# A change to a kernel

A Trainium2 kernel in raw Bass. Each change is traced through the code before it is run; then its result is given, and at the end why.

## The inputs

From the reference program:

~~~python
D_MODEL = 1024
BATCH = 1
SEQ = 512
DEPTH = 2
N_MIXERS = 4
D_FF = 2816
NORM_EPS = 1e-6
N_SUBLAYERS = 3
N_ADA = 3 * N_SUBLAYERS
POOL_WINDOWS = (2, 4, 8, 16)
POOL_GROUP = D_MODEL // len(POOL_WINDOWS)
POOL_MAX_W = max(POOL_WINDOWS)
FOX_HEADS = 16
FOX_HEAD_DIM = D_MODEL // FOX_HEADS
FOX_BLOCK = 128
S5_GROUP = 16
S5_GROUPS = D_MODEL // S5_GROUP
S5_STATE = 64
S5_DT_MIN = 1e-3
S5_DT_MAX = 1e-1
CONV_WIDTH = 3
LAYERS_PER_MIXER = tuple(len(range(m, DEPTH, N_MIXERS)) for m in range(N_MIXERS))
HEAD_DIM = 64
A_HEADS = 8
B_HEADS = 4
DILATED_CONFIGS = ((128, 1), (512, 4), (2048, 16))
MAX_WINDOW = 2048
Q_BLOCK = 128
A_WIDTH = A_HEADS * HEAD_DIM
B_QK_WIDTH = B_HEADS * 2 * HEAD_DIM
B_V_WIDTH = B_HEADS * 2 * HEAD_DIM
ATTN_IN = 3 * A_WIDTH + 2 * B_QK_WIDTH + B_V_WIDTH
ATTN_OUT = A_WIDTH + B_V_WIDTH
ATTN_SPLITS = (A_WIDTH, 2 * A_WIDTH, 3 * A_WIDTH, 3 * A_WIDTH + B_QK_WIDTH, 3 * A_WIDTH + 2 * B_QK_WIDTH)
LRU_WIDTH = D_MODEL
LRU_BLOCKS = 8
def setup_inputs(seed=0):
    out = dict(first_inputs(seed))
    for name, value in second_inputs(seed + 1).items():
        if name != "x":
            out[name + "_2"] = value
    return out
def setup_inputs(seed=0):
    import zlib
    import numpy as np
    out = dict(_drawn_inputs(seed))
    spreads = {}
    factors = {'norm_g': 3.893,
     'pool_scale': 3.228,
     'fox_q_gain': 8.0,
     'fox_k_gain': 8.0,
     'attn_norm_2': 3.626,
     'a_q_norm_2': 32.708,
     'a_k_norm_2': 40.372,
     'b_q_norm_2': 7.292,
     'b_k_norm_2': 7.352,
     'b_sub_norm_2': 157.857,
     'b_lam_q1_2': 32.448,
     'b_lam_k1_2': 200.0,
     'rec_norm_2': 20.439,
     'rec_conv_b_2': 13.783,
     'rec_gate_a_b_2': 58.646,
     'rec_gate_x_b_2': 57.278,
     'ffn_norm_2': 18.45,
     'ffn_conv_b_2': 31.924}
    for name, (base, spread) in spreads.items():
        noise = np.random.default_rng([zlib.crc32(name.encode()), seed]).standard_normal(out[name].shape)
        drawn = base * np.exp(spread * noise) if base else spread * noise
        out[name] = __import__('jax').numpy.asarray(drawn.astype(out[name].dtype))
    for name, factor in factors.items():
        out[name] = (out[name] * factor).astype(out[name].dtype)
    return out
~~~

## The kernel

This version passes the check below. Parts that the changes do not touch are left out, as marked.

~~~python
from contextlib import ExitStack, nullcontext
import numpy as np
import concourse.bass as bass
from concourse import mybir
F32, F32R, BF16, I32 = mybir.dt.float32, mybir.dt.float32r, mybir.dt.bfloat16, mybir.dt.int32
ALU = mybir.AluOpType
ACT = mybir.ActivationFunctionType
S, D, KT = 512, 1024, 8
DFF, FFN2 = 2816, 3072
NSUB = 6
ADA = 3 * D
EPS = 1e-6
RING = 4
# ... lines 14 to 28 left out
SUM_SLOT = 3
HALF = S // 2
STAT = 256
FULL_TILES = {"start": 4, "ffn": 2, "poolmix": 0, "project": 1}
# ... lines 33 to 47 left out
def tail_signals(nt, full):
    order = [(t, None) for t in range(full)] + [(t, h) for h in range(2) for t in range(full, 4)]
# ... lines 50 to 57 left out
def x_parts(nm):
    full = 4 + nm["full"]
    return [(k, None) for k in range(full)] + [(k, h) for h in range(2) for k in range(full, KT)]
# ... lines 61 to 63 left out
def make_plan(upto=None):
    seq = [("start", {})]
    for s in range(NSUB):
# ... lines 67 to 69 left out
        elif s == 4:
# ... lines 71 to 85 left out
    for i, (kind, f) in enumerate(seq):
        normed = i + 1 < len(seq) and seq[i + 1][0] == "norm"
        full = FULL_TILES[kind] if normed else 4
        st = dict(f, kind=kind, full=full, **at)
        plan.append(st)
        add = dict.fromkeys(at, 0)
        if kind == "start":
            add.update(g=2, x=6)
        elif kind == "norm":
            st["full"] = plan[-2]["full"]
# ... lines 96 to 98 left out
        elif kind == "ffn":
# ... lines 100 to 106 left out
            if full < 4:
                add["x"] += 4 - full
                add["td"] = tail_signals(nt, full)[2]
        elif kind == "poolmix":
            add.update(c=2, g=4, x=10)
        elif kind == "attproj":
            add.update(c=24 + f["fox"], g=6, q=4)
        elif kind == "attend":
            add.update(g=1, a=HEADS, o=KT - 1)
        elif kind == "project":
            add.update(c=8, g=2, x=9, td=tail_signals(8, full)[2])
        elif kind == "rec":
            add.update(c=8 + 2 + 8, g=2 + 4 + 2, o=KT)
        elif kind == "finish":
# ... lines 121 to 123 left out
    for st, after in zip(plan, plan[1:] + [None]):
        st["next"] = after if after is not None and after["kind"] == "norm" else None
# ... lines 126 to 128 left out
def build(nc, A, out, upto=None):
    plan, NCH = make_plan(upto)
    ctx = ExitStack()
    with ctx:
# ... lines 133 to 151 left out
        with ExitStack() as temps:
            WK = sb("WK", [128, 4, S], F32, temps)
# ... lines 154 to 206 left out
        def gelu_at(i):
            return acc_tiles[:, 8:12, :] if i == 0 else WK[:, :, :]
# ... lines 209 to 230 left out
        xt_done, x_ready, sq_ready, sq_added, sq_used, mean_ready = (sem(n) for n in (
            "xt_done", "x_ready", "sq_ready", "sq_added", "sq_used", "mean_ready"))
# ... lines 233 to 262 left out
        def x_count(nm, i):
            return nm["x"] - (6 if nm["full"] == 4 else 10 - nm["full"]) + i + 1 - (i > 3)
# ... lines 265 to 272 left out
            return par[:, c:c + n]
        def attn_scales(fox):
            return [0, 0, 1, 1] if fox else [2, 3, 4, 5]
        def qk_dst(fox, i):
            if fox:
                return (QB if i < 2 else KB)[:, 4 * (i % 2):4 * (i % 2) + 4, :]
            return (QB if i % 2 == 0 else KB)[:, 4 * (i // 2):4 * (i // 2) + 4, :]
        block = ctx.enter_context(nc.Block())
        @block.sync
        def _(sp):
            sp.dma_start(par[:, :], A["params"][:, 0:NCOL]).then_inc(par_in, 16)
            sp.dma_start(ident[:, :], A["ident"]).then_inc(par_in, 16)
            sp.dma_start(maskf[:, :], A["mask"]).then_inc(par_in, 16)
            sp.dma_start(bones[:, :], A["bones"]).then_inc(par_in, 16)
            sp.dma_start(condb, A["params"][0:1, NCOL + NBAND:].broadcast_to((128, D))).then_inc(par_in, 16)
            sp.dma_start(XIN, A["x"].rearrange("b (a p) c -> p (b a) c", p=128)).then_inc(x_in, 16)
            def load(c, slot):
                sp.dma_start(raw[:, slot, :], A["stream"][c, :, :]).then_inc(raw_full[slot], 16)
            for m in range(16):
                if m >= 8:
# ... lines 293 to 300 stand in the diff
                with sp.Fori(1, rounds) as i:
                    for r in range(RING):
                        sp.wait_ge(lo_done, i * RING + (r + 1 - RING))
                        load(i * RING + r, r)
            for c in range(max(rounds, 1) * RING, NCH):
                sp.wait_ge(lo_done, c + 1 - RING)
                load(c, c % RING)
            rows = out[0].rearrange("(a p) c -> p a c", p=128)
            sp.wait_ge(out_rows, 1)
            sp.dma_start(rows[:, :, 0:512], XOUT[:, :, 0:512]).then_inc(out_done, 16)
            for a in range(4):
                sp.wait_ge(out_vec if a % 2 else out_act, a // 2 + 1)
                sp.dma_start(rows[:, a, 512:D], XOUT[:, a, 512:D]).then_inc(out_done, 16)
            sp.wait_ge(out_done, 80)
        @block.gpsimd
        def _(pl):
            steps = [0]
            def pool_link(ins):
                steps[0] += 1
# ... lines 320 to 325 stand in the diff
                    pl.wait_ge(ada_step, m + 1 - ADA_RING)
                pl.dma_start(ada_tiles[m % ADA_RING], A["stream"][NCH + s * NADA + j, :, :]).then_inc(ada_in[m % ADA_RING], 16)
            for st in plan:
                if st["kind"] == "attend":
                    if st["fox"]:
                        pl.wait_ge(cum_done, 1)
                        for qt in range(4):
                            pl.dma_start(negcum[:, SEG[qt]:SEG[qt + 1]], HT[0:HEADS, 0, 0:128 * (qt + 1)]).then_inc(cum_out, 16)
                        pl.wait_ge(cum_out, 64)
                    for i in range(PAIRS):
                        pair = st["a"] // 2 + i
                        if pair >= 2:
                            pl.wait_ge(s_ready, 8 * (pair - 1))
                        if i == 1:
                            pl.wait_ge(qk_done, 2 * st["q"])
                        for u in range(2):
                            h, slot = 2 * tile_of(st["fox"], i) + u, 2 * (pair % 2) + u
                            if st["fox"]:
                                pl.dma_start(TB[slot], negcum[h:h + 1, :].broadcast_to((128, SEG[4]))).then_inc(bias_in[slot], 16)
                            else:
                                table = h if h < 8 else 8 + (h - 8) // 2
                                pl.dma_start(TB[slot], A["alibi"][table, :, :]).then_inc(bias_in[slot], 16)
                        for u in range(2) if st["fox"] else ():
                            slot = 2 * (pair % 2) + u
                            pl.wait_ge(bias_in[slot], 16 * (i // 2 + 1))
                            for qt in range(4):
                                diagonal = TB[slot][:, SEG[qt + 1] - 128:SEG[qt + 1]]
                                ins = pl.tensor_tensor(diagonal, diagonal, maskf[:, :], ALU.add)
                            ins.then_inc(bias_masked, 1)
                        if not st["fox"] and i >= COMBINED:
                            k = i - COMBINED
                            v, y, t = pst[:, 0, :], RS[:, k % 2, :], pst[:, 1, :]
                            pl.wait_ge(sub_summed, 4 * k + 4)
                            pool_link(pl.tensor_scalar(v, SZ[:, k % 2, :], 1.0 / 128, EPS, ALU.mult, ALU.add))
                            pool_link(pl.tensor_scalar(y.bitcast(I32), v.bitcast(I32), -0.5, RSQRT_SEED, ALU.mult, ALU.add))
                            for step in range(3):
                                pool_link(pl.tensor_tensor(t, v, y, ALU.mult))
                                pool_link(pl.tensor_tensor(t, t, y, ALU.mult))
                                pool_link(pl.tensor_scalar(t, t, -0.5, 1.5, ALU.mult, ALU.add))
                                ins = pl.tensor_tensor(y, t, y, ALU.mult)
# ... lines 366 to 368 left out
                if st["kind"] == "rec":
                    for t in range(KT):
                        pl.wait_ge(rc_ready, t + 1)
                        if t >= 1:
                            pl.wait_ge(ix_done, 2 * t)
                        pl.tensor_tensor(lru_x, AH[:, t, :].bitcast(F32), AL[:, t, :].bitcast(F32), ALU.add)\
                            .then_inc(ix_done, 1)
                        pl.wait_ge(gates_done, 2 * t + 2)
                        pl.wait_ge(ix_done, 2 * t + 1)
                        pl.tensor_tensor(lru_i(t), lru_i(t), lru_x, ALU.mult).then_inc(ix_done, 1)
        @block.scalar
        def _(act):
# ... lines 381 to 388 left out
            def split_until(n):
                while at["split"] < min(n, NCH):
                    split(at["split"])
                    at["split"] += 1
# ... lines 393 to 404 left out
            def square(nm, k, h=None):
                i = x_parts(nm).index((k, h))
# ... lines 407 to 410 left out
                if i >= 4:
                    act.wait_ge(sq_added, nm["sa"] + i - 3)
                slot = (i - 1) % 3 if i >= 1 and k else SUM_SLOT
                F(WK[:, slot, cols(h)], X[:, k, cols(h)], ACT.Square).then_inc(sq_ready, 1)
# ... lines 415 to 429 left out
            def norm_head(nm):
                halved = range(4 + nm["full"], KT)
                split_until(nm["c"] + 1)
                for k in halved:
                    square(nm, k, 0)
                if nm["full"] == 0:
                    square(nm, 4, 1)
                    square(nm, 5, 1)
                seed(nm, 0)
                if nm["full"] == 1:
                    square(nm, 5, 1)
                split_until(nm["c"] + 2)
                h_hi(nm, 0)
                h_hi(nm, 1)
                square(nm, 6, 1)
                h_hi(nm, 2)
                h_hi(nm, 3)
                square(nm, 7, 1)
            def tilewise_tail(st, c, nt):
                nm = st["next"]
# ... lines 450 to 454 left out
                for t in range(st["full"]):
# ... lines 456 to 459 left out
                norm_head(nm)
# ... lines 461 to 475 left out
            def hidden_group(st, e, g, c_end, cv, j, dt, it):
# ... lines 477 to 479 left out
                else:
                    for t in range(4):
                        col = COL["ffnconv"] + ((st["conv"] * 12 + j) * 4 + t) * 4
                        if isinstance(it, int):
                            w2, b = par[:, col + 2:col + 3], par[:, col + 3:col + 4]
                        else:
                            w2 = par[:, bass.ds(it * 32 + (col + 2), 1)]
                            b = par[:, bass.ds(it * 32 + (col + 3), 1)]
                        F(WK[:, t, :], PS[g % 2][:, t, :], ACT.Identity, bias=b, scale=w2).then_inc(conv_base, 1)
                    act.wait_ge(bank_free, g + 1 + it * 2)
                    F(SG[:, :, :], WK[:, 0:2, :], ACT.Gelu_apprx_tanh).then_inc(gate_act, 1)
                if st["conv"] is None:
                    act.wait_ge(bank_free, g + 1 + it * 2)
                else:
                    act.wait_ge(prod, cv + 1 + it * 2)
                dst = AH[:, dt:dt + 2, :] if isinstance(dt, int) else AH[:, bass.ds(dt, 2), :]
                F(dst, PR[:, :, :], ACT.Copy).then_inc(act_hi, 1)
            for st in plan:
                kind, c, g = st["kind"], st["c"], st["g"]
# ... lines 499 to 504 stand in the diff
                            h_hi(st, j)
                    else:
                        for j in range(4, m - 1):
                            h_hi(st, j)
# ... lines 509 to 518 stand in the diff
                    e, cv, j = st["e"], st["cv"], 0
                    c_last = c + sum(4 * ng + nt for ng, nt in st["halves"])
                    for ng, nt in st["halves"]:
                        pairs = ng // 2
                        with act.Fori(0, pairs) as it:
                            for u in range(2):
                                base = at["split"]
                                for cc in range(base + 4 * u, base + 4 * u + 4):
                                    split(cc, it * 8)
                                hidden_group(st, e + u, g + u, c + 4 * (u + 1), cv + u, j + u,
                                             it * 4 + 2 * u, it)
                        at["split"] += 8 * pairs
                        e, cv, g, c, j = e + 2 * pairs, cv + 2 * pairs, g + 2 * pairs, c + 8 * pairs, j + 2 * pairs
                        if ng % 2:
                            split_until(c + 4 + RING)
                            hidden_group(st, e, g, c + 4, cv, j, 4 * pairs, 0)
                            e, cv, g, c, j = e + 1, cv + 1, g + 1, c + 4, j + 1
                        for half in range(2):
                            if half == 1 and c + nt // 2 == c_last:
                                tilewise_tail(st, c, nt)
                            else:
                                split_until(c + nt // 2 + RING)
                            c += nt // 2
                            g += 1
                elif kind == "poolmix":
# ... lines 544 to 550 stand in the diff
                elif kind == "project":
                    split_until(c + 4 + RING)
                    tilewise_tail(st, c + 4, 8)
                elif kind == "attproj":
                    def square_hi(idx, t):
                        act.wait_ge(qk_square, idx + 1)
                        F(SH[:, t, :], WK[:, t, :], ACT.Copy).then_inc(qk_hi, 1)
                    for i in range(4):
                        c_end = c + 4
                        if st["fox"] and i == 0:
                            split_until(c + 3 + RING)
                            act.wait_ge(f_neg, 1)
                            F(piece[0:HEADS, 512:1024], piece[0:HEADS, 0:512], ACT.Exp).then_inc(f_exp, 1)
                            c_end = c + 5
                        split_until(c_end + RING)
                        act.wait_ge(chunk_used, c_end)
                        dst = qk_dst(st["fox"], i)
                        q = st["q"] + i
                        for t in range(4):
                            F(dst[:, t, :], PS[g % 2][:, t, :], ACT.Copy).then_inc(act_step, 1)
                            if t == 0 and i > 0:
                                act.wait_ge(qk_done, 2 * q)
                            F(WK[:, t, :], PS[g % 2][:, t, :], ACT.Square).then_inc(qk_square, 1)
# ... lines 574 to 591 left out
                elif kind == "attend":
# ... lines 593 to 632 left out
                elif kind == "rec":
                    c0, g0 = c, g
                    def rec_base(t):
                        col = COL["recconv"] + t * 5
                        F(WK[:, t % 4, :], PS[(g0 + t // 4) % 2][:, t % 4, :], ACT.Identity, bias=par[:, col + 4:col + 5],
                          scale=par[:, col + 3:col + 4]).then_inc(rc_base, 1)
                    def rec_hi(t):
                        act.wait_ge(rc_conv, t + 1)
                        F(AH[:, t, :], WK[:, t % 4, :], ACT.Copy).then_inc(rc_hi, 1)
# ... lines 642 to 701 left out
                elif kind == "finish":
# ... lines 703 to 705 left out
                elif kind == "start":
                    for k in range(KT):
                        act.wait_ge(xt_done, k + 1)
                        F(X[:, k, :], PS[k // 4][:, k % 4, :], ACT.Copy).then_inc(x_ready if k % 4 < 3 else bank_free, 1)
                        if k:
                            square(st["next"], k - 1)
                    square(st["next"], KT - 1)
        @block.vector
        def _(dve):
# ... lines 715 to 724 left out
            def split_until(n):
                while at["split"] < min(n, NCH):
                    split(at["split"])
                    at["split"] += 1
# ... lines 729 to 753 left out
            link(nc.vector.tensor_tensor_reduce(WK[:, 0, 0:64], P("lam", 0, 64), P("lam", 64, 64), 1.0, 0.0,
                                                ALU.mult, ALU.add, lam[:, 0:1]))
            nc.vector.tensor_tensor_reduce(WK[:, 0, 64:128], P("lam", 128, 64), P("lam", 192, 64), 1.0, 0.0,
# ... lines 757 to 780 left out
            def ada0(k):
                for m in (2 * k, 2 * k + 1):
                    dve.wait_ge(ada0_in[m % 8], 16 * (m // 8 + 1))
                    ada_sum(ADA0[:, m % 8, :], 0, k if m % 2 else 8 + k).then_inc(ada0_step, 1)
            def ada0_done(k, n):
                dve.wait_ge(ada0_step, 2 * (k + n))
                scale = mod[:, 0, 8 + k:8 + k + n]
                link(TT(mod[:, 0, k:k + n], mod[:, 0, k:k + n], P("adab", k, n), ALU.add))
                link(TT(scale, scale, P("adab", 8 + k, n), ALU.add))
                link(STT(scale, scale, 1.0, P("ng", k, n), ALU.add, ALU.mult))
# ... lines 791 to 800 left out
            def add_square(nm, k, h=None):
                i = x_parts(nm).index((k, h))
                dve.wait_ge(sq_ready, nm["sq"] + i + 1)
                if i > 1:
                    dve.wait_ge(sq_added, nm["sa"] + i - 1)
                total = WK[:, SUM_SLOT, cols(h)]
                TT(total, total, WK[:, (i - 1) % 3, cols(h)], ALU.add).then_inc(sq_added, 1)
            def norm_mean(nm, h):
                dve.wait_ge(sq_used, norm_at(nm, h))
                a, ps = slice(2 * h, 2 * h + 2) if nm["n"] else slice(0, 4), PS[nm["g"] % 2]
                TS(st4[:, 0, a], ps[:, 2 + h, STAT + a.start:STAT + a.stop], 1.0 / D, EPS, ALU.mult, ALU.add)\
                    .then_inc(mean_ready, 1)
            def norm_root(nm, h):
                a = slice(2 * h, 2 * h + 2) if nm["n"] else slice(0, 4)
                v, y, t_ = st4[:, 0, a], st4[:, 1, a], st4[:, 2, a]
                dve.wait_ge(seed_ready, norm_at(nm, h))
                link(TT(t_, v, y, ALU.mult))
                link(STT(t_, t_, -0.5, y, ALU.mult, ALU.mult))
                STT(y, t_, 1.5, y, ALU.add, ALU.mult).then_inc(root_ready, 1)
            def h_scale(nm, j):
                (k, h), s = h_parts(nm)[j], nm["s"]
                gain = mod[:, s, 8 + k:9 + k] if s is not None else P(nm["gain"], nm["gcol"] + k)
                if j in (0, nm["m"]):
                    dve.wait_ge(rb_ready, norm_at(nm, h or 0))
                if j >= 2:
                    dve.wait_ge(h_ready, nm["h"] + j - 1)
                STT(part_of(HT[:, j % 2, :], h), part_of(X[:, k, :], h), gain, root_bank(PS[nm["g"] % 2], h),
                    ALU.mult, ALU.mult).then_inc(ht_done if j < len(h_parts(nm)) - 1 else bank_free, 1)
            def h_lo(nm, j):
                (k, h), s = h_parts(nm)[j], nm["s"]
                dve.wait_ge(hh_done, nm["h"] + j + 1)
                ht, hh, hl = HT[:, j % 2, cols(h)], HH[:, k, cols(h)].bitcast(F32), HL[:, k, cols(h)]
                if s is not None:
                    STT(hl, ht, mod[:, s, k:k + 1], hh, ALU.add, ALU.subtract).then_inc(h_ready, 1)
                else:
                    TT(hl, ht, hh, ALU.subtract).then_inc(h_ready, 1)
            def norm_head(nm, add_x):
                halved = range(4 + nm["full"], KT)
                for k in halved:
                    add_x(k, 0)
# ... lines 841 to 850 stand in the diff
                    add_x(5, 1)
                h_scale(nm, 0)
                if nm["full"] == 1:
                    add_square(nm, 5, 1)
                h_scale(nm, 1)
                h_lo(nm, 0)
                add_x(6, 1)
                h_scale(nm, 2)
                h_lo(nm, 1)
                add_square(nm, 6, 1)
                h_scale(nm, 3)
                h_lo(nm, 2)
# ... lines 863 to 868 stand in the diff
                if s:
                    link(STT(mod[:, s, 8:16], mod[:, s, 8:16], 1.0, P("ng", KT * s, KT), ALU.add, ALU.mult))
                gate = mod[:, s, 16:24]
                half = 1.0 if s % 3 == 1 else 0.5
                link(TS(gate, gate, half, half, ALU.mult, ALU.add))
                if s == 1:
                    link(TT(gate, gate, P("pscale", 0, KT), ALU.mult))
            def tilewise_tail(st, c, g, nt, gate):
                nm, signals = st["next"], tail_signals(nt, st["full"])[1]
                def add_x(k, h=None):
                    by_chunk, n = signals[k - 4, h]
                    if nm is None:
                        dve.wait_ge(chunk_used, c + chunks_to(nt, k - 4))
                    elif by_chunk:
                        dve.wait_ge(chunk_used, c + n)
                    else:
                        dve.wait_ge(tile_done, st["td"] + n)
                    x, p = X[:, k, cols(h)], PS[g % 2][:, k - 4, cols(h)]
                    if gate is None:
                        ins = TT(x, p, x, ALU.add)
                    else:
                        ins = STT(x, p, gate[:, k:k + 1], x, ALU.mult, ALU.add)
                    ins.then_inc(bank_free if k == 7 and h != 0 else x_ready, 1)
                for t in range(st["full"]):
                    split_until(c + chunks_to(nt, t) + RING - 1)
                    add_x(4 + t)
                    if nm:
                        for k in (1, 2, 3, 4) if t == 0 else (4 + t,):
                            add_square(nm, k)
                    elif st is plan[-2] and t == 1:
                        dve.wait_ge(xt_done, KT + 1)
                        nc.vector.tensor_copy(XOUT[:, :, 0:512], PS[(g + 1) % 2][:, :, :]).then_inc(out_rows, 1)
                if nm:
                    norm_head(nm, add_x)
                else:
                    split_until(c + nt // 2 + RING)
            def pair_scores(pair, i, fox, g, rounds):
                if 0 in rounds and i >= 2:
                    dve.wait_ge(tr_done, before(pair - 1, 5, 3))
                for rnd, qts in enumerate(ROUNDS):
                    for u in range(2) if rnd in rounds else ():
# ... lines 910 to 912 left out
                        elif rnd == 0:
# ... lines 914 to 934 left out
            def hidden_group(st, e, g, cv, j, dt, it):
# ... lines 936 to 939 left out
                else:
                    for tap in (1, 0):
                        sh = 2 - tap
                        for t in range(4):
                            col = COL["ffnconv"] + ((st["conv"] * 12 + j) * 4 + t) * 4 + tap
                            w = par[:, col:col + 1] if isinstance(it, int) else par[:, bass.ds(it * 32 + col, 1)]
                            dve.wait_ge(conv_base if tap else tap_done, 4 * cv + t + 1 + it * 8)
                            y = WK[:, t, sh:S]
                            ins = STT(y, PS[g % 2][:, t, 0:S - sh], w, y, ALU.mult, ALU.add)
                            if tap:
                                ins.then_inc(tap_done, 1)
                            elif t == 3:
                                ins.then_inc(bank_free, 1)
                    dve.wait_ge(gate_act, e + 1 + it * 2)
                    TT(PR[:, :, :], SG[:, :, :], WK[:, 2:4, :], ALU.mult).then_inc(prod, 1)
                dve.wait_ge(act_hi, e + 1 + it * 2)
                dst, hi = ((AL[:, dt:dt + 2, :], AH[:, dt:dt + 2, :]) if isinstance(dt, int) else
                           (AL[:, bass.ds(dt, 2), :], AH[:, bass.ds(dt, 2), :]))
                TT(dst, PR[:, :, :], hi.bitcast(F32), ALU.subtract).then_inc(a_ready, 1)
            for st in plan:
# ... lines 960 to 989 stand in the diff
                        if m == KT:
                            h_scale(st, 4)
                            h_scale(st, 5)
                            h_lo(st, 4)
                        norm_mean(st, 1)
                        if m == KT:
                            h_scale(st, 6)
                            h_lo(st, 5)
                        norm_root(st, 1)
                        if m == KT:
                            h_scale(st, 7)
                            h_lo(st, 6)
                            h_lo(st, 7)
                        h_scale(st, m)
# ... lines 1004 to 1013 stand in the diff
                    c_last = c + sum(4 * ng + nt for ng, nt in st["halves"])
                    ada = ADA_BY.get(st["gate"])
                    for ng, nt in st["halves"]:
                        if ada:
                            for u in range(ng):
                                for i in range(4):
                                    split_until(c + RING + 1 + i)
                                    ada_until(min(ada, at["ada"] + (1 if i < 3 else 2)))
                                hidden_group(st, e, g, cv, j, 2 * u, 0)
                                e, cv, g, c, j = e + 1, cv + 1, g + 1, c + 4, j + 1
                            ada_until(min(ada, at["ada"] + 1))
                        pairs = 0 if ada else ng // 2
                        with dve.Fori(0, pairs) if pairs else nullcontext(0) as it:
                            for u in range(2) if pairs else ():
                                base = at["split"]
                                for cc in range(base + 4 * u, base + 4 * u + 4):
                                    split(cc, it * 8)
                                hidden_group(st, e + u, g + u, cv + u, j + u, it * 4 + 2 * u, it)
                        at["split"] += 8 * pairs
                        e, cv, g, c, j = e + 2 * pairs, cv + 2 * pairs, g + 2 * pairs, c + 8 * pairs, j + 2 * pairs
                        if ng % 2 and not ada:
                            split_until(c + 4 + RING)
                            hidden_group(st, e, g, cv, j, 4 * pairs, 0)
                            e, cv, g, c, j = e + 1, cv + 1, g + 1, c + 4, j + 1
                        for half in range(2):
                            if half == 1 and c + nt // 2 == c_last:
                                tilewise_tail(st, c, g, nt, gate)
                            else:
                                split_until(c + nt // 2 + RING)
                                add_out(st, g, c + nt // 2, 4 * half, gate)
                            c += nt // 2
                            g += 1
                elif kind == "poolmix":
                    gate, nm = mod[:, st["s"], 16:24], st["next"]
                    for part in range(2):
                        dve.wait_ge(chunk_used, c + part + 1)
                        link(nc.vector.tensor_copy(ZT[:, 2:4, 512 * part:512 * part + 512], PS[(g + part) % 2][:, 2:4, :]))
# ... lines 1051 to 1057 stand in the diff
                        STT(x, PS[(g + 2 + k // 4) % 2][:, k % 4, cols(h)], gate[:, k:k + 1], x, ALU.mult, ALU.add)\
# ... lines 1059 to 1067 stand in the diff
                    add_out(st, g, c + 4, 0, gate)
                    tilewise_tail(st, c + 4, g + 1, 8, gate)
                elif kind == "attproj":
                    for i in range(4):
                        c += 4
                        if st["fox"] and i == 0:
                            split_until(c - 1 + RING - 1)
                            dve.wait_ge(chunk_used, c - 1)
                            z, e_, w = (piece[0:HEADS, 512 * k:512 * k + 512] for k in range(3))
                            m, p, zz, mn = accf[0:HEADS, 5120:5632], SG[0:HEADS, 0, :], SG[0:HEADS, 1, :], PR[0:HEADS, 0, :]
                            TS(mn, PS[(g + 1) % 2][0:HEADS, 0, :], P("bf")[0:HEADS, :], None, ALU.add).then_inc(f_read, 1)
                            dve.wait_ge(f_read, 1)
                            link(TS(w, mn, -1.0, None, ALU.mult))
                            TT(z, w, mn, ALU.min).then_inc(f_neg, 1)
                            link(TS(m, mn, 0.0, None, ALU.min))
                            c += 1
                            split_until(c - 2 + RING)
                            dve.wait_ge(f_exp, 1)
                            log1p_half(w, e_, zz, p)
                            link(STT(p, w, -2.0, m, ALU.mult, ALU.add))
# ... lines 1088 to 1093 left out
                        for t in range(4):
                            dve.wait_ge(qk_hi, 4 * q + t + 1)
                            TT(SL[:, t, :], WK[:, t, :], SH[:, t, :].bitcast(F32), ALU.subtract).then_inc(qk_lo, 1)
                        for p in range(2):
# ... lines 1098 to 1101 left out
                            y, t = PR[:, :, :], WK[:, 2 * p:2 * p + 2, :]
# ... lines 1103 to 1119 left out
                elif kind == "attend":
# ... lines 1121 to 1173 left out
                elif kind == "rec":
# ... lines 1175 to 1180 left out
                    def rec_tap(t, tap):
# ... lines 1182 to 1186 left out
                        y = WK[:, t % 4, sh:S]
                        STT(y, PS[(g0 + t // 4) % 2][:, t % 4, 0:S - sh], par[:, col:col + 1], y, ALU.mult, ALU.add)\
                            .then_inc(rc_tap if tap else rc_conv, 1)
                    def rec_lo(t):
                        dve.wait_ge(rc_hi, t + 1)
                        TT(AL[:, t, :], WK[:, t % 4, :], AH[:, t, :].bitcast(F32), ALU.subtract).then_inc(rc_ready, 1)
# ... lines 1193 to 1244 left out
                elif kind == "finish":
# ... lines 1246 to 1249 left out
        def _(pe):
            MM = nc.tensor.matmul
            def unit(c, half, g, operands, first, last, dc=0, swap=False, lo_after=None, signal=None, after_halves=False):
# ... lines 1253 to 1255 left out
                def weights(part, j):
                    return part[:, r, 512 * half + 128 * j:512 * half + 128 * j + 128]
# ... lines 1258 to 1277 left out
                elif signal:
                    mm.then_inc(signal, 1)
            def group(c, g, n, tiles, ready=None, inserts=None, dc=0, dg=0, swap=False, skip_after=99, nm=None):
# ... lines 1281 to 1283 left out
                elif g >= 2:
# ... lines 1285 to 1297 left out
            def halved_units(c, g, nm, inserts, skip_after):
                ps, m = PS[g % 2], nm["m"]
                for h in range(2):
                    for k in range(m):
# ... lines 1302 to 1306 left out
                        def weights(part, j):
                            o = 512 * (k % 2) + 128 * j
                            return part[:, cc % RING, o:o + 128]
# ... lines 1310 to 1332 left out
            def keep_busy(g, n):
                for _ in range(n):
                    MM(PS[g % 2][:, 1, :], identb[:, :], maskb[:, :].unsqueeze(1).broadcast_to((128, 4, 128)),
                       start=True, stop=True, skip_group_check=True)
            def square_sums(nm, h):
                ps, halves = PS[nm["g"] % 2], (h,) if nm["n"] else (0, 1)
                pe.wait_ge(sq_added, nm["sa"] + x_parts(nm).index((7, h if nm["n"] else None)))
                for a in (a for half in halves for a in (2 * half, 2 * half + 1)):
                    mm = MM(ps[:, 2 + h, STAT + a:STAT + a + 1], WK[:, SUM_SLOT, 128 * a:128 * a + 128], ones[:, 0:1],
# ... lines 1342 to 1359 left out
            def tilewise(st, c, g, nt, operand, ready=None):
                nm, behind = st["next"], 0
                order, signals, _ = tail_signals(nt, st["full"])
                pe.wait_ge(bank_free, g - 1)
                for t, h in order:
                    if h == 1:
                        pe.wait_ge(x_ready, x_count(nm, x_parts(nm).index((4 + t, 0))))
# ... lines 1367 to 1454 left out
                                             OT[:, pair % 2, qt, :], ident[:, :])
                mm.then_inc(o_turned, 1)
            def h_tile(k, j):
                return HH[:, k, :], HL[:, k, :]
            def a_tile(k, j):
                return AH[:, k, :], AL[:, k, :]
            pe.wait_ge(par_in, 80)
            pe.wait_ge(const_done, 4)
            for st in plan:
                kind, c, g, n = st["kind"], st["c"], st["g"], st["n"]
                h_ready_at = lambda k: [(h_ready, st["h"] - KT + k + 1)]
                nm = plan[plan.index(st) - 1] if kind in ("ffn", "attproj", "rec", "poolmix") else None
                if kind == "start":
                    pe.wait_ge(x_in, 16)
                    for k in range(KT):
                        for a in range(4):
                            mm = nc.tensor.transpose(PS[k // 4][:, k % 4, 128 * a:128 * a + 128],
                                                     XIN[:, a, 128 * k:128 * k + 128], ident[:, :])
                        mm.then_inc(xt_done, 1)
# ... lines 1474 to 1482 stand in the diff
                    e = st["e"]
                    c_last = c + sum(4 * ng + nt for ng, nt in st["halves"])
                    for ng, nt in st["halves"]:
                        pairs, e2 = ng // 2, e
                        if nm:
                            group(c, g, KT, h_tile, h_ready_at, nm=nm)
                            group(c + 4, g + 1, KT, h_tile)
                            c, g, e2, pairs, nm = c + 8, g + 2, e2 + 2, pairs - 1, None
                        with pe.Fori(0, pairs) as it:
                            for u in range(2):
                                group(c + 4 * u, g + u, KT, h_tile, dc=it * 8, dg=it * 2)
                        c, g, e2 = c + 8 * pairs, g + 2 * pairs, e2 + 2 * pairs
                        if ng % 2:
                            group(c, g, KT, h_tile)
                            c, g, e2 = c + 4, g + 1, e2 + 1
                        for half in range(2):
                            if half == 1 and c + nt // 2 == c_last:
                                tilewise(st, c, g, nt, lambda j, k: (AH[:, k, :], AL[:, k, :]))
                            else:
# ... lines 1502 to 1504 left out
                elif kind == "poolmix":
                    for h in range(2):
                        for part in range(2):
                            pe.wait_ge(lo_done, c + part + 1)
                            if h == 0:
                                pe.wait_ge(x_ready, nm["x"])
                            else:
                                pe.wait_ge(bank_free, g + part - 1)
                            r, ps = (c + part) % RING, PS[(g + part) % 2]
                            for kk in range(4):
                                k, w = 4 * part + kk, slice(256 * kk, 256 * kk + 256)
# ... lines 1516 to 1528 left out
                    nm = st["next"]
# ... lines 1530 to 1546 left out
                    for d in range(4, KT):
                        pe.wait_ge(x_ready, x_count(nm, x_parts(nm).index((d, 0))))
# ... lines 1549 to 1553 left out
                elif kind == "attproj":
# ... lines 1555 to 1597 left out
                elif kind == "attend":
# ... lines 1599 to 1614 left out
                elif kind == "project":
                    if st["src"] == "attend":
                        ga = g - 1
                        attended = plan[plan.index(st) - 1]
# ... lines 1619 to 1630 left out
                elif kind == "rec":
# ... lines 1632 to 1643 left out
                elif kind == "finish":
                    turn_back(g, 1)
def _pack(inp):
# ... lines 1647 to 1662 left out
    def ffn(w_in, w_out, halves):
        width, g0, k0 = w_in.shape[1] // 2, 0, 0
        for ng, nt in halves:
# ... lines 1666 to 1670 left out
            part = w_out[128 * k0:128 * (k0 + nt)]
            dense(part, (0,))
            if k0:
                tilewise(part, 512)
            else:
                dense(part, (512,))
# ... lines 1677 to 1776 left out
~~~

## The check

Each version is built for the chip and then run in the instruction-level simulator with its race detector on. The run must end, and the outputs must be finite and agree with the reference within bounds. A version can fail by a data race, a semaphore race, a deadlock, NaN or inf, wrong values, a read of memory that it has not written, or a refusal by the build. The simulator fills memory that was never written with NaN and refuses most reads of bytes that still belong to an earlier tile.

## Change 1, to the kernel above

~~~diff
--- before.py
+++ after.py
@@ -293,8 +293,8 @@
                     sp.wait_ge(ada0_step, m - 7)
                 j = m // 2 if m % 2 else 8 + m // 2
                 sp.dma_start(ADA0[:, m % 8, :], A["stream"][NCH + j, :, :]).then_inc(ada0_in[m % 8], 16)
-                if m in (3, 7, 9, 11):
-                    load((3, 7, 9, 11).index(m), (3, 7, 9, 11).index(m))
+                if m in (7, 9, 11, 13):
+                    load((m - 7) // 2, (m - 7) // 2)
             sp.dma_start(bands[:, 0:NBAND], A["params"][:, NCOL:NCOL + NBAND]).then_inc(bands_in, 16)
             rounds = NCH // RING
             if rounds > 1:
@@ -320,6 +320,11 @@
                 ins.then_inc(pool_step, 1)
                 pl.wait_ge(pool_step, steps[0])
             pl.memset(ones[:, :], 1.0).then_inc(const_done, 1)
+            for k in range(1, KT):
+                pl.wait_ge(sq_ready, k + 1)
+                if k > 1:
+                    pl.wait_ge(sq_added, k - 1)
+                pl.tensor_tensor(WK[:, SUM_SLOT, :], WK[:, SUM_SLOT, :], WK[:, (k - 1) % 3, :], ALU.add).then_inc(sq_added, 1)
             pl.wait_ge(ada0_step, 12)
             for m, (s, j) in enumerate(ADA_ORDER):
                 if m >= ADA_RING:
@@ -499,6 +504,7 @@
                 if kind == "norm":
                     m = st["m"]
                     if m == 0:
+                        split_until(1)
                         seed(st, 0)
                         split_until(c + RING)
                         for j in range(KT):
@@ -509,10 +515,12 @@
                         seed(st, 1)
                         if m == KT:
                             h_hi(st, m - 1)
-                        split_until(c + 3)
+                        else:
+                            split_until(c + 3)
                         for j in range(m, 2 * m):
                             h_hi(st, j)
-                        split_until(c + RING)
+                        if m < KT:
+                            split_until(c + RING)
                         for j in range(2 * m, m + KT):
                             h_hi(st, j)
                 elif kind == "ffn":
@@ -544,7 +552,7 @@
                     for part in range(2):
                         act.wait_ge(chunk_used, c + part + 1)
                         F(ZT[:, 0:2, 512 * part:512 * part + 512], PS[(g + part) % 2][:, 0:2, :], ACT.Copy).then_inc(mixed, 1)
-                        split_until(c + part + 1 + RING)
+                    split_until(c + RING)
                     for k in range(4):
                         square(st["next"], k)
                     norm_head(st["next"])
@@ -841,10 +849,6 @@
                     add_square(nm, k, 0)
                     if k == halved[0]:
                         split_until(nm["c"] + 1)
-                if nm["full"] == 0:
-                    for k in (4, 5):
-                        add_x(k, 1)
-                        add_square(nm, k, 1)
                 norm_mean(nm, 0)
                 norm_root(nm, 0)
                 if nm["full"] == 1:
@@ -863,6 +867,32 @@
                 add_x(7, 1)
                 h_lo(nm, 3)
                 add_square(nm, 7, 1)
+            def pool_head(nm, add_x):
+                add_x(4, 0)
+                add_square(nm, 3)
+                for k in range(5, KT):
+                    add_x(k, 0)
+                    add_square(nm, k - 1, 0)
+                add_x(4, 1)
+                add_square(nm, 7, 0)
+                add_x(5, 1)
+                add_square(nm, 4, 1)
+                norm_mean(nm, 0)
+                add_square(nm, 5, 1)
+                norm_root(nm, 0)
+                add_x(6, 1)
+                split_until(nm["c"] + 2)
+                h_scale(nm, 0)
+                h_scale(nm, 1)
+                h_lo(nm, 0)
+                add_x(7, 1)
+                add_square(nm, 6, 1)
+                h_scale(nm, 2)
+                h_lo(nm, 1)
+                h_scale(nm, 3)
+                h_lo(nm, 2)
+                add_square(nm, 7, 1)
+                h_lo(nm, 3)
             def modulation(s):
                 lo = 16 if s == 0 else 0
                 link(TT(mod[:, s, lo:24], mod[:, s, lo:24], P("adab", 24 * s + lo, 24 - lo), ALU.add))
@@ -960,30 +990,32 @@
                 kind, c, g = st["kind"], st["c"], st["g"]
                 if kind == "start":
                     dve.wait_ge(cond_done, 1)
-                    ada0(0)
-                    for k in (1, 3, 5):
-                        add_square(st["next"], k)
-                        add_square(st["next"], k + 1)
-                        ada0(1 + k // 2)
-                    add_square(st["next"], 7)
+                    for k in range(4):
+                        ada0(k)
                     ada0_done(0, 4)
+                    split_until(1)
+                    ada0(4)
                 elif kind == "norm":
                     m = st["m"]
                     if m == 0:
                         norm_mean(st, 0)
                         norm_root(st, 0)
-                        split_until(2)
                         for k in range(KT):
                             h_scale(st, k)
                             if k >= 1:
                                 h_lo(st, k - 1)
-                            if k in (1, 3, 5):
-                                ada0(4 + k // 2)
-                                if k == 5:
-                                    ada0(7)
-                                ada0_done(4 + k // 2, 1 if k < 5 else 2)
-                                if k < 5:
-                                    split_until(3 + k // 2)
+                            if k == 1:
+                                split_until(2)
+                                ada0_done(4, 1)
+                            elif k == 3:
+                                ada0(5)
+                                ada0_done(5, 1)
+                                split_until(3)
+                            elif k == 5:
+                                ada0(6)
+                                split_until(4)
+                                ada0(7)
+                                ada0_done(6, 2)
                         h_lo(st, KT - 1)
                     else:
                         split_until(c + 2)
@@ -1004,10 +1036,11 @@
                         for j in range(m + 1, m + KT):
                             h_scale(st, j)
                             h_lo(st, j - 1)
-                            if j == 2 * m - 1:
+                            if j == 2 * m - 1 and m < KT:
                                 split_until(c + 3)
                         h_lo(st, m + KT - 1)
-                        split_until(c + RING)
+                        if m < KT:
+                            split_until(c + RING)
                 elif kind == "ffn":
                     e, cv, j = st["e"], st["cv"], 0
                     gate = None if st["gate"] is None else mod[:, st["gate"], 16:24]
@@ -1051,7 +1084,6 @@
                         dve.wait_ge(mixed, part + 1)
                         dve.sem_inc(mixed_all, 1)
                         dve.sem_inc(bank_free, 1)
-                        split_until(c + part + 1 + RING)
                     def add_x(k, h=None):
                         dve.wait_ge(pooled, x_parts(nm).index((k, h)) + 1)
                         x = X[:, k, cols(h)]
@@ -1059,9 +1091,11 @@
                             .then_inc(bank_free if k == 3 or (k == 7 and h) else x_ready, 1)
                     for k in range(4):
                         add_x(k)
-                        if k:
-                            add_square(nm, k)
-                    norm_head(nm, add_x)
+                        if k >= 2:
+                            add_square(nm, k - 1)
+                        if k == 2:
+                            split_until(nm["c"] + 1)
+                    pool_head(nm, add_x)
                 elif kind == "project":
                     gate = None if st["gate"] is None else mod[:, st["gate"], 16:24]
                     split_until(c + 4 + RING)
@@ -1474,9 +1508,7 @@
                 elif kind == "norm":
                     if st["m"] == 0:
                         pe.wait_ge(bank_free, g)
-                        keep_busy(g, 5)
                         square_sums(st, 0)
-                        keep_busy(g, 8)
                         spread_root(st, 0)
                         keep_busy(g, 5)
                 elif kind == "ffn":
~~~

### Trace

1. Hunks, in order.
 - SP: ring chunks 0 to 3 are issued at m = 7, 9, 11, 13. Touches `raw`, `raw_full`.
 - Pool: seven new adds, WK slots 0 to 2 into slot 3, with `sq_ready` and `sq_added`.
 - ACT norm, m == 0: split(0) before `seed`.
 - ACT norm, m == KT: the splits to c+3 and c+RING go.
 - ACT poolmix: splits reach c+4 rather than c+6.
 - DVE `norm_head`: the full == 0 block goes. New `pool_head`.
 - DVE start: squares removed, `ada0(0..4)` in a run, split(0) inside.
 - DVE norm: split and `ada0` order for m == 0, fewer splits for m == KT.
 - DVE poolmix: two splits moved, squares delayed by one.
 - PE: two `keep_busy` calls removed.

2. SP. For m >= 8 the wait is `ada0_step >= m - 7`, so chunk 0 needs no step, chunk 1 (m = 9) needs 2, chunk 2 needs 4, chunk 3 (m = 13) needs 6, and m = 15 needs 8. DVE's first four `ada0` calls give 8 steps before its first split. Those calls read m = 0..7, all loaded without a wait. `ada0(4)` needs m = 8, 9, which wait for steps 1 and 2. No cycle here.

3. Pool adds against ACT squares. Start has sq = sa = 0 if its norm's counters begin at zero, as these are the first squares. Square k = 0 goes to slot 3, square k to (k-1)%3. Pool k = 1 waits `sq_ready >= 2`, which covers squares 0 and 1. Pool k = 2 waits `sq_ready >= 3` and `sq_added >= 1`; k = 7 waits 8 and 6. Each read of slot 3 therefore follows completion of the previous Pool write by semaphore. The Trainium skill's GPSIMD page requires this only across cores, and here it holds regardless.
 Overwrites: square 4 reuses slot 0 and waits `sq_added >= 1`, the add that read square 1. Square 7 reuses slot 0 and waits 4, the add that read square 4. Both close on `act.wait_ge(sq_added, nm["sa"] + i - 3)`.
 Operands are F32 in SBUF, and no PSUM is touched, so the engine is legal.

4. Can `sq_added` be met by a different engine's increment? PE waits for sa + 7, and Pool makes exactly 7. The next norm's DVE increments follow `sq_ready` of later squares, which ACT issues after `seed`, which needs `mean_ready`, which DVE gives after `sq_used`, which PE gives after `sq_added >= 7`. All Pool increments precede DVE's. Later writers of WK are behind the same chain. The earlier `lam` writes to `WK[:, 0, ...]` by DVE must already be ordered before ACT's square 1; those lines are partly left out. Pool reads after ACT's write, so it adds no new pair without that order.

5. Could Pool's new wait starve something? Behind it stands `pl.wait_ge(ada0_step, 12)` and the ada loads. ACT's start squares need `xt_done` from PE and `sq_added` from Pool. PE needs `par_in`, `const_done`, `x_in`; Pool's own `const_done` increment is issued before the loop. No dependence runs back to the ada tiles.

6. DVE start and first norm. `ada0_done(0, 4)` waits 8, met. `split_until(1)` presumably waits for ACT's high part of chunk 0 (those lines are left out). ACT issues split(0) before `seed`, after start's squares, none of which need DVE. If ACT had kept `seed` first, it would wait for `mean_ready` behind DVE's split; the added `split_until(1)` in ACT closes that cycle.
 In the norm: k = 1 splits chunk 1 and `ada0_done(4, 1)` waits 10, met by `ada0(4)`. k = 3: `ada0(5)`, wait 12. k = 5: `ada0(6)`, `ada0(7)`, then wait 16. `h_scale(4)`, (5), (6) each come after the `ada0_done` that makes their gain. ACT does splits 1 to 3 before `h_hi`, needing only SP loads already released by steps up to 6. Chunks 2 and 3 are split no earlier relative to `ada0` than before. Whether split(0) overlaps XIN is an unseen allocation, but ACT has waited for all eight `xt_done`, so the transposes have read it.

7. PE `keep_busy`. It writes `PS[g % 2][:, 1, :]` with start=True and carries no wait or increment. `square_sums` writes bank 2 + h. By the Trainium skill's PSUM page, clearing is per bank, so bank 2 does not lean on bank 1. `pe.wait_ge(bank_free, g)` remains.

8. Norm with m == KT. The printed h_scale calls 4 to 7 for KT and `h_scale(st, m)` directly otherwise imply m in 0, 4, 8. Is KT the norm before poolmix? The assigning lines are left out, but poolmix works on halves and takes `c=2`. Its PE code waits `lo_done >= c + part + 1`, at most c+2, and DVE still executes `split_until(c + 2)`. ACT's `norm_head` gives c+2 also. Were another stage to follow, for instance attproj, its own first `split_until` would catch up.

9. Poolmix splits. ACT: both ZT copies, then chunks c+2, c+3. Their ring slots held c-2, c-1, used long before. DVE: `split_until(nm["c"] + 1)` is c+3 after add_x(2), then `split_until(nm["c"] + 2)` is c+4 in `pool_head`. ACT issued both high parts before its squares, so no wait points backwards. Then nm's norm with m = 4: ACT splits c+3 before h_hi 4..7, DVE at j = 7, and both finish c+RING. Parts k < 4 use weight chunks nm.c and nm.c+1 (`512 * (k % 2)`), already ready; chunks 2 and 3 serve k >= 4. That closes.

10. `pool_head` order. `x_parts` for full 0: indices 0..3 whole, 4..7 half 0, 8..11 half 1. add_x runs 0..11 in order. add_square runs 1, 2 in the loop, then 3, 4, 5, 6, 7, 8, 9, 10, 11. Sum slots match ACT's (i-1)%3, and each add waits for its predecessor.
 ACT order: squares 0..9, seed, h_hi 0, h_hi 1, square 10, h_hi 2, h_hi 3, square 11. DVE's `norm_mean(0)` needs PE's sums, needing sa + 7, which add 7 gave. Add 8 writes columns of half 1 while PE reads half 0: disjoint. `norm_root` waits for seed, which needs square 9, needing X(5,1), already added, and sa + 6.
 DVE then add_x(6,1): PE's second-half pooling waits for x_ready of (d,0), all given; if PE placed it after `spread_root`, `root_ready` has been given too. The exact PE lines 1530 to 1553 are only partly printed.

11. Tail. h_scale 0, 1, h_lo 0; add_x(7,1); add 10 needs square 10, behind h_hi 1, fed by h_scale 1. h_scale(2) waits one h_lo, given. h_lo(1), h_scale(3) waits two, given; h_lo(2) needs h_hi 2, behind square 10, which needs X(6,1) and sa + 7. Add 11 needs square 11, behind h_hi 3, fed by h_scale 3; square 11 waits sa + 8, given. h_lo(3) is last. Every wait is fed.

12. Weighing. No fault follows from the printed lines. The riskiest new access is Pool's read-modify-write of `WK[:, SUM_SLOT, :]`, closed by `pl.wait_ge(sq_added, k - 1)` and, against ACT's square 0, by `pl.wait_ge(sq_ready, k + 1)`. Remaining risk lies in unseen aliases and PE's pooling order. The forecast is that the version passes.

Verdict before the run: it passes the check (chance of passing: 85 in 100).

### Result

The version passed the check. It also gave the right result on a Trainium2 chip.

## Why change 1 passed

A near version deadlocked:

~~~text
DeadlockException: Deadlock detected!
simulate(): machine quiescent with 26 timeline(s) still parked — deadlock:
  Core 0: DVE waits for ACT, ACT waits for DVE.
  The program has branches, so an instruction said to be still to come may never run.
  Core 0: DVE is stuck at I-4989 (EventSemaphore, just before kernel.py:815): sq_ready (Sem132) is 29 and must be >= 30. ACT I-1147 (Activation, kernel.py:419) 
~~~

From that version to this one:

~~~diff
--- before.py
+++ after.py
@@ -890,7 +890,7 @@
                 h_scale(nm, 2)
                 h_lo(nm, 1)
-                add_square(nm, 7, 1)
                 h_scale(nm, 3)
                 h_lo(nm, 2)
+                add_square(nm, 7, 1)
                 h_lo(nm, 3)
             def modulation(s):
~~~

The fragile place is the end of `pool_head`, where DVE and ACT feed each other in turn. ACT's `norm_head` is unchanged and ends `h_hi(nm, 2)`, `h_hi(nm, 3)`, `square(nm, 7, 1)`. So square 11, the last of this norm's twelve parts, sits behind `h_hi(nm, 3)`, which needs the tile that DVE makes in `h_scale(nm, 3)`. The wait inside `h_hi` is in left-out lines.

DVE's `add_square(nm, 7, 1)` waits `dve.wait_ge(sq_ready, nm["sq"] + i + 1)` with i = 11, so it must come after `h_scale(nm, 3)`. The passing order is `h_scale(nm, 3)`, `h_lo(nm, 2)`, `add_square(nm, 7, 1)`.

The near version issued the add before `h_scale(nm, 3)`. Its message says DVE waits for ACT and ACT for DVE, with `sq_ready` at 29 and 30 needed: exactly one square short. With `nm["sq"]` = 18 (likely; the plan is partly unprinted), squares 0 to 10 give 29 and square 11 would give 30. The message names ACT's I-1147 at kernel.py:419. With the five lines added to the Pool block above it, that is the `ACT.Square` line in `square`, so I-1147 is likely square 11 itself, the increment that DVE waits for. What holds ACT before it is cut off in the message; by the code it is `h_hi(nm, 3)`.

The deciding rule is that each of these two engines runs its queue in order, so a wait may not stand ahead of an instruction of the same engine on which the wait's own producer depends. The moved line is the only difference between the versions.

The trace in hindsight. Step 11 decided it: "Add 11 needs square 11, behind h_hi 3, fed by h_scale 3" is the dependence that the near version broke. Step 12 named Pool's add into `SUM_SLOT` as the riskiest access. That add is closed as stated, but the near run's fault lay in the order at the end of `pool_head`.

Steps 4, 6, 8, 9 and 10 leaned in part on left-out lines: the `lam` ordering, `split`, the norm with m == KT, the chunk index in `halved_units` and PE's pooling order. The simulator pass settles those doubts for the check; the right result on the chip was given for that run.

To carry over. When one engine's square and add order is rearranged around `h_scale` and `h_lo`, write the partner engine's unchanged order beside it and check that each wait's producer is not queued behind something the waiting engine has yet to issue.
